# A change to a kernel

A Trainium2 kernel in raw Bass. Each change is traced through the code before it is run; then its result is given, and at the end why.

## The inputs

From the reference program:

~~~python
D_MODEL = 1024
BATCH = 1
SEQ = 256
DEPTH = 2
N_A_LAYERS = DEPTH // 2
N_B_LAYERS = DEPTH - N_A_LAYERS
PLE_DIM = 256
DN_ALPHA = (2.0 * DEPTH) ** 0.25
DN_BETA = (8.0 * DEPTH) ** -0.25
NORM_EPS = 1e-5
ML_HEADS = 8
ML_QK_DIM = D_MODEL // (2 * ML_HEADS)
ML_V_DIM = D_MODEL // ML_HEADS
ML_CHUNK = 64
ML_Q_END = ML_HEADS * ML_QK_DIM
ML_K_END = 2 * ML_HEADS * ML_QK_DIM
ML_V_END = ML_K_END + ML_HEADS * ML_V_DIM
ML_I_END = ML_V_END + ML_HEADS
ML_F_END = ML_I_END + ML_HEADS
ML_IN_COLS = ML_F_END + D_MODEL
MLA_HEADS = 8
MLA_NOPE_DIM = 128
MLA_ROPE_DIM = 64
MLA_V_DIM = 128
MLA_KV_RANK = 256
MLA_Q_RANK = 384
ROPE_THETA = 10000.0
ATTN_BLOCK = 128
PEER_HEADS = 8
PEER_N_KEYS = 128
PEER_N_EXPERTS = PEER_N_KEYS * PEER_N_KEYS
PEER_KEY_DIM = 256
PEER_HALF = PEER_KEY_DIM // 2
PEER_TOPK = 16
PEER_BLOCK = 128
DEPTH_2 = 1
RET_HEADS = 4
RET_QK_DIM = 128
RET_V_DIM = 256
RET_CHUNK = 128
RET_QK_W = RET_HEADS * RET_QK_DIM
RET_V_W = RET_HEADS * RET_V_DIM
def setup_inputs(seed=0):
    out = dict(first_inputs(seed))
    for name, value in second_inputs(seed + 1).items():
        if name != "x":
            out[name + "_2"] = value
    return out
def setup_inputs(seed=0):
    import zlib
    import numpy as np
    out = dict(_drawn_inputs(seed))
    spreads = {}
    factors = {'kv_norm_g': 4.924, 'b_q_norm_g': 6.532, 'na_rel_bias_2': 8.0, 'ffn2_post_norm_2': 3.654}
    for name, (base, spread) in spreads.items():
        noise = np.random.default_rng([zlib.crc32(name.encode()), seed]).standard_normal(out[name].shape)
        drawn = base * np.exp(spread * noise) if base else spread * noise
        out[name] = __import__('jax').numpy.asarray(drawn.astype(out[name].dtype))
    for name, factor in factors.items():
        out[name] = (out[name] * factor).astype(out[name].dtype)
    return out
~~~

## The kernel

This version passes the check below. Parts that the changes do not touch are left out, as marked.

~~~python
from contextlib import ExitStack
import numpy as np
import concourse.bass as bass
from concourse import mybir
P = 128
D = 1024
T = 256
TB = T // P
KC = D // P
RING = 4
BODY = 8
F32 = mybir.dt.float32
# ... lines 13 to 20 left out
LAYERS = 2
DN_ALPHA = (2.0 * LAYERS) ** 0.25
NORM_EPS = 1e-5
RMS_EPS = 1e-6
BIG = 1e30
LOWEST = -3.0e38
ROUND = 12582912.0
TWO_PI_A = 6.28125
TWO_PI_B = float(np.float32(2 * np.pi - 6.28125))
PI_BELOW = 3.1415925
H8 = 8
ML_SCALE = 64 ** -0.5
GATE_ROWS = [slice(0, H8), slice(32, 32 + H8)]
GATE_WIDTH = 32 + H8
KV_RANK, ROPE, Q_RANK = 256, 64, 384
LATENTS = KV_RANK + ROPE + Q_RANK
MLA_SCALE = (128 + 64) ** -0.5
TOPK = 16
EXPERT_TILES = 128
GROUP = 4
GROUPS = T // GROUP
LOOPED_U = 48
FIRST_GROUP = 52
# ... lines 44 to 50 stand in the diff
FF_TILES = 2816 // P
PEER_TILES = [("wq", 16), ("keys", 2), ("u", EXPERT_TILES), ("v", EXPERT_TILES), ("ple_proj", 2), ("ple_gate", 8)]
STREAM = (
    [("a_qk", 8), ("a_v", 8), ("a_og", 8), ("a_out", 8)]
    + [(f"{n}0", k) for n, k in PEER_TILES]
    + [("kv_q_down", 8), ("uq_rope", 3), ("up_k", 2), ("up_v", 2), ("uq_nope", 3), ("b_out", 8)]
# ... lines 57 to 68 stand in the diff
    for name, n in items:
        out[name] = at
        at += n
    return out
def attention_order(name, first, last):
    heads = H8 if name != "ret" else RET_H
    out = [((name, s, 0), 1) for s in first]
    for h in range(heads):
        if h + 1 < heads:
            out += [((name, s, h + 1), 1) for s in first]
        out += [((name, s, h), 1) for s in last]
    return out
def spaced_order(name):
    out = [((name, "scores", 0), 1)]
    for h in range(H8):
        out += [((name, "scores", h + 1), 1)] if h + 1 < H8 else []
        out += [((name, "out", h - 1), 1)] if h else []
        out += [((name, "probs", h), 1)]
    return out + [((name, "out", H8 - 1), 1)]
def peer_slots(layer):
    return [(f"wq{layer}", 16), (f"scores{layer}", 8), (f"u{layer}", EXPERT_TILES + GROUPS)]
def u_slot(layer, j):
    return SLOT[f"u{layer}"] + j + min(max(j - FIRST_GROUP, 0), GROUPS)
# ... lines 92 to 99 left out
SLOT_ORDER = (
    [("gates", 1), ("a_qk", 8), ("gate_cols", 1)]
    + attention_order("ml", ["decay", "scores"], ["out"])
    + turn("ml_out") + turn("ln0_0") + peer_slots(0) + turn("ln0_1") + turn("x1")
    + [("latents", 3), ("up_k", 8), ("uq_nope", 8), ("rope", 2)]
    + attention_order("mla", ["scores"], ["probs", "out"])
    + turn("ln1_0") + peer_slots(1) + turn("ln1_1")
    + turn("rms1") + [("ffn1", 2 * FF_TILES)] + turn("rms2") + [("nqk", 8)] + turn("rqk")
    + spaced_order("na") + attention_order("ret", ["scores"], ["out"])
    + turn("ret") + turn("merged") + turn("rms3") + [("ffn2", 2 * FF_TILES)]
)
TILE = starts(STREAM)
SPLIT_STAGES = {"a_qk", "a_v", "a_og", "a_out", "b_out", "wq0", "u0", "v0", "ple_gate0", "kv_q_down", "wq1", "u1", "v1", "ple_gate1", "ffn1_in", "ffn1_out",
                "rqk", "rv", "rg", "nqk", "nv", "g_ret", "g_na", "ret_out", "mix_out", "ffn2_in", "ffn2_out"}
PART_TURNS = ["ml_out", "ln0_0", "ln0_1", "x1", "ln1_0", "ln1_1", "rms1", "rms2", "ret", "merged", "rms3"]
# ... lines 115 to 127 left out
SLOT = starts(SLOT_ORDER)
# ... lines 129 to 131 left out
def program(nc, a, out):
    with ExitStack() as ctx:
# ... lines 134 to 148 left out
        ident = sbuf("ident", [P, P])
# ... lines 150 to 166 left out
        def acc_rows(tb):
            return ps[:, 2 * tb:2 * tb + 2, :].rearrange("p a b -> p (a b)")
        def bank(s):
            return ps[:, 4 + s % 4, :]
# ... lines 171 to 207 left out
        acc_moved = sem("acc_moved")
# ... lines 209 to 269 left out
        def take_high(act, name, j, turns=0):
            i = TILE[name] + j
            tile_here(act, i, turns * (BODY // RING))
            part_free(act, i, turns)
            nc.scalar.copy(part(w_hi, i)[:, used(name)], tile(i)[:, used(name)]).then_inc(tiles_hi, 1)
# ... lines 275 to 277 left out
        def take_low(eng, name, j, turns=0):
            i, n = TILE[name] + j, SPLIT[name] + j
            eng.wait_ge(tiles_hi, turns * BODY + n + 1)
            at = used(name)
            eng.tensor_tensor(part(w_lo, i)[:, at], tile(i)[:, at], part(w_hi, i)[:, at], ALU.subtract
                              ).then_inc(tiles_low[LOW[n][0]], 1)
        def slot_free(pe, s, turns=0):
            if s >= 4:
                pe.wait_ge(slot_moved[s % 4], turns + s // 4)
        def slot_here(eng, s, turns=0):
            eng.wait_ge(slot_full[s % 4], turns + s // 4 + 1)
        def moved(eng, s, n=1):
            for k in range(max(s, s + n - 4), s + n):
                eng.wait_ge(slot_moved[k % 4], k // 4 + 1)
        def full(ins, s):
            return ins.then_inc(slot_full[s % 4], 1)
        def free(ins, s):
            return ins.then_inc(slot_moved[s % 4], 1)
        def acc_here(eng, name, tb=TB - 1):
            eng.wait_ge(acc_full, TB * ACC[name] + tb + 1)
        def acc_gone(eng, name):
            eng.wait_ge(acc_moved, TB * ACC[name] + TB)
        def acc_free(pe, name, tb):
            if ACC[name]:
                pe.wait_ge(acc_moved, TB * (ACC[name] - 1) + tb + 1)
# ... lines 303 to 314 left out
        ml_qk = buf(0, KC, T)
# ... lines 316 to 321 left out
        ml_rows = buf(9 * BK, 14, T)
        ml_sel = buf(15 * BK, H8, P)
        ml_gate_w = buf(12 * BK, KC, GATE_WIDTH)
        ml_bias = buf(12 * BK + 512, 1)
        ml_mask = buf(12 * BK + 640, P)
# ... lines 327 to 369 left out
        sig_ret = buf(9 * BK, TB, D)
        sig_na = buf(10 * BK, TB, D)
# ... lines 372 to 376 left out
        na_oT = buf(14 * BK, 4, T)
# ... lines 378 to 381 left out
        merged = buf(0, TB, D)
        merged_tmp = buf(BK, TB, D)
        GAIN_ML, GAIN_KV, GAIN_Q, GAIN_FFN1, GAIN_MIX, GAIN_FFN2 = 0, 8, 10, 13, 21, 29
        CONSTS = [(ident[:], "ident"), (iota[:], "iota"), (ml_sel[0:H8], "ml_sel"), (ml_mask, "ml_mask"),
# ... lines 386 to 421 left out
        def _(pool):
# ... lines 423 to 432 left out
            def load_p(layer):
                moved(pool, group_slot(layer, GROUPS - 1))
                pool.dma_start(pT, a[f"p{layer}"]).then_inc(p_in, 16)
            def experts(layer):
                name = f"u{layer}"
                for j in range(BODY):
                    take_low(pool, name, j)
                with pool.Fori(1, LOOPED_U // BODY, 1) as turns:
                    for j in range(BODY):
                        take_low(pool, name, j, turns)
                for j in range(LOOPED_U, EXPERT_TILES):
                    if low_on_pool(name, j):
                        take_low(pool, name, j)
# ... lines 446 to 464 left out
            pool.wait_ge(turn_ready, 2 * TURN["rms1"] + 2)
# ... lines 466 to 470 left out
            for dst, name in ((ret_cos, "ret_cos"), (ret_sin, "ret_sin"), (na_colmask, "na_colmask"),
                              (ret_logit, "ret_logit"), (ret_up, "ret_up"), (ret_down, "ret_down")):
                src = a[name] if name != "ret_logit" else a[name].to_broadcast([P, 2 * RET_H])
                pool.dma_start(dst, src).then_inc(mix_in, 16)
# ... lines 475 to 477 left out
        def _(pe):
            def begins_tile(mm):
                mm.then_inc(tiles_begun, 1)
            def to_acc(name, lhs, n, width=D):
                halves = [(f, min(512, width - 512 * f)) for f in range((width + 511) // 512)]
                for k in range(n):
                    i = TILE[name] + k
                    tile_here(pe, i)
                    for tb in range(TB):
                        if k == 0:
                            acc_free(pe, name, tb)
                        for f, cnt in halves:
                            mm = nc.tensor.matmul(acc[:, 2 * tb + f, 0:cnt], lhs(k, tb),
                                                  tile(i)[:, 512 * f:512 * f + cnt],
                                                  start=(k == 0), stop=(k == n - 1))
                            if tb == f == 0:
                                begins_tile(mm)
                mm.then_inc(acc_full, TB)
# ... lines 496 to 499 left out
            def split_tall(name, j, s, turns=0):
                i = TILE[name] + j
                hi_here(name, j, turns)
                slot_free(pe, s, turns * 2)
# ... lines 504 to 513 left out
                full(mm, s)
# ... lines 515 to 541 left out
            def turn_over(name, src, width=P):
                if name in FILLERS:
                    s = SLOT[f"turn_{name}"]
                    slot_free(pe, s)
                    for _ in range(FILLERS[name][0]):
                        nc.tensor.matmul(bank(s), zeros[:, 0:P], zeros[:], start=True, stop=True)
                for q in range(4):
# ... lines 549 to 551 left out
                    slot_free(pe, s)
                    for c in range(2):
                        for tb in range(TB):
                            at = (2 * q + c) * P
                            mm = nc.tensor.transpose(bank(s)[:, (2 * c + tb) * P:(2 * c + tb + 1) * P],
                                                     src[:, tb, at:at + P], ident[:])
                    full(mm, s)
# ... lines 559 to 562 left out
            def tokens(src):
                return lambda k, tb: src[:, k, tb * P:(tb + 1) * P]
            pe.wait_ge(xt_in, 16)
            pe.wait_ge(gate_w_in, 48)
            pe.wait_ge(zeros_set, 1)
            s = SLOT["gates"]
            for k in range(KC):
                mm = nc.tensor.matmul(bank(s)[0:GATE_WIDTH, 0:T], ml_gate_w[:, k, :], XT[:, k, :],
                                      start=(k == 0), stop=(k == KC - 1))
            full(mm, s)
            for j in range(8):
                if j == 0:
                    pe.wait_ge(xt_split, 1)
                split_tall("a_qk", j, SLOT["a_qk"] + j)
            split_to_acc("a_v")
            pe.wait_ge(consts_in, 16 * CONST_LOADS)
            pe.wait_ge(gates_scanned, 1)
            pe.wait_ge(floor_ready, 1)
            s = SLOT["gate_cols"]
            slot_free(pe, s)
            for c, row in ((0, 6), (2, 9)):
                for tb in range(TB):
                    mm = nc.tensor.matmul(bank(s)[:, (c + tb) * H8:(c + tb + 1) * H8],
                                          ml_rows[0:H8, row, tb * P:(tb + 1) * P], ident[0:H8, 0:H8],
# ... lines 587 to 605 stand in the diff
            ml_first(0)
            for h in range(H8):
                split_wide("a_og", h, (x_hi, x_lo), h, h == 0, h == H8 - 1)
                if h + 1 < H8:
                    ml_first(h + 1)
                moved(pe, SLOT[("ml", "scores", h)])
                s = SLOT[("ml", "out", h)]
                slot_free(pe, s)
                w = ml_p[:, h % 2]
                nc.tensor.matmul(bank(s)[:, 0:129], w[:, 0:P], ml_v[:, 0, h, :], start=True, stop=True)
                nc.tensor.matmul(bank(s)[:, T:T + 129], w[:, P:T], ml_v[:, 0, h, :], start=True, stop=False)
                full(nc.tensor.matmul(bank(s)[:, T:T + 129], w[:, T:T + P], ml_v[:, 1, h, :],
                                      start=False, stop=True), s)
            turn_over("ml_out", ml_hn)
            moved(pe, SLOT["turn_ml_out"], 4)
            split_to_acc("a_out")
            def peer(layer):
                turn_over(f"ln{layer}_0", X)
                moved(pe, SLOT[f"turn_ln{layer}_0"], 4)
                for j in range(16):
                    split_tall(f"wq{layer}", j, SLOT[f"wq{layer}"] + j)
                moved(pe, SLOT[f"wq{layer}"], 16)
                for half in range(2):
                    i = TILE[f"keys{layer}"] + half
                    tile_here(pe, i)
                    for tb in range(TB):
                        for g in range(2):
                            s = SLOT[f"scores{layer}"] + 4 * half + 2 * tb + g
                            slot_free(pe, s)
# ... lines 635 to 640 left out
                            full(mm, s)
# ... lines 642 to 648 left out
                for k, src in enumerate((route_index[0], FV, route_index[1])):
                    for tb in range(TB):
                        at = T * (k // 2) + tb * P
                        mm = nc.tensor.transpose(routes[:, k % 2, at:at + P], src[:, tb].rearrange("p h k -> p (h k)"),
                                                 ident[:])
                mm.then_inc(routes_here, 1)
                def gate_group(n):
                    s = group_slot(layer, n)
                    slot_free(pe, s)
# ... lines 658 to 662 left out
                    full(mm, s)
# ... lines 664 to 678 left out
                to_acc(f"ple_proj{layer}", tokens(pT), 2)
                turn_over(f"ln{layer}_1", X)
                moved(pe, SLOT[f"turn_ln{layer}_1"], 4)
# ... lines 682 to 684 left out
            moved(pe, SLOT["turn_x1"], 4)
            split_to_acc("kv_q_down", width=LATENTS)
            pe.wait_ge(latents_ready, 1)
            for q, parts in enumerate((((0, 0), (P, 1)), ((320, 0), (320 + P, 1)), ((320 + 2 * P, 0), (None, 1)))):
                s = SLOT["latents"] + q
                slot_free(pe, s)
                for at, c in parts:
                    for tb in range(TB):
                        src = latent[:, tb, at:at + P] if at is not None else \
                            rope_k2[:, tb].rearrange("p a b c -> p (a b c)")
                        mm = nc.tensor.transpose(bank(s)[:, (2 * c + tb) * P:(2 * c + tb + 1) * P], src, ident[:])
                full(mm, s)
            moved(pe, SLOT["latents"], 3)
            def up(name, lat, n):
                for k in range(n):
                    tile_here(pe, TILE[name] + k)
                for h in range(H8):
                    s = SLOT[name] + h
                    slot_free(pe, s)
# ... lines 704 to 711 left out
                    full(mm, s)
            to_acc("uq_rope", lambda k, tb: latT[:, 2 + k, tb * P:(tb + 1) * P], 3, width=512)
            up("up_k", 0, 2)
            to_acc("up_v", lambda k, tb: latT[:, k, tb * P:(tb + 1) * P], 2)
            up("uq_nope", 2, 3)
            pe.wait_ge(rope_ready, 1)
            for q in range(2):
                s = SLOT["rope"] + q
                slot_free(pe, s)
                for c in range(2):
                    for tb in range(TB):
                        src = q_rot[:, tb].rearrange("p a b c -> p (a b c)")[:, (2 * q + c) * P:(2 * q + c + 1) * P]
                        mm = nc.tensor.transpose(bank(s)[:, (2 * c + tb) * P:(2 * c + tb + 1) * P], src, ident[:])
                full(mm, s)
            def mla_scores(h):
                s = SLOT[("mla", "scores", h)]
                slot_free(pe, s)
# ... lines 729 to 733 left out
                for tb in range(TB):
                    nc.tensor.matmul(bank(s)[:, 2 * tb * P:2 * tb * P + P], ident[:], mla_mask[:],
# ... lines 736 to 740 left out
                full(mm, s)
            moved(pe, SLOT["up_k"], 8)
            moved(pe, SLOT["uq_nope"], 8)
            moved(pe, SLOT["rope"], 2)
# ... lines 745 to 747 left out
            def b_out_of(h):
                moved(pe, SLOT[("mla", "out", h)])
                split_wide("b_out", h, (x_hi, x_lo), h, h == 0, h == H8 - 1)
            for h in range(H8):
# ... lines 752 to 755 left out
                slot_free(pe, s)
                for k in range(3):
                    mm = nc.tensor.transpose(bank(s)[:, k * P:(k + 1) * P], mla_p[:, h % 2, k * P:(k + 1) * P],
                                             ident[:])
                full(mm, s)
                if h:
                    b_out_of(h - 1)
                moved(pe, s)
                s = SLOT[("mla", "out", h)]
                slot_free(pe, s)
                nc.tensor.matmul(bank(s)[:, 0:T], mla_v[:, 0, h * P:(h + 1) * P], mla_pT[:, h % 2, 0:T],
                                 start=True, stop=False)
                full(nc.tensor.matmul(bank(s)[:, P:T], mla_v[:, 1, h * P:(h + 1) * P], mla_pT[:, h % 2, T:T + P],
# ... lines 769 to 771 left out
            def ffn(n):
# ... lines 773 to 778 left out
                for j in range(FF_TILES):
                    moved(pe, sbase + 2 * j + 1)
                    split_wide(f"ffn{n}_out", j, (act_hi, act_lo), j, j == 0, j == FF_TILES - 1)
            turn_over("rms1", xn)
            moved(pe, SLOT["turn_rms1"], 4)
            ffn(1)
            turn_over("rms2", xn)
            moved(pe, SLOT["turn_rms2"], 4)
# ... lines 787 to 793 left out
            def na_scores(h):
                s = SLOT[("na", "scores", h)]
                slot_free(pe, s)
# ... lines 797 to 800 left out
                full(mm, s)
            def na_out(h):
                moved(pe, SLOT[("na", "probs", h)])
                s = SLOT[("na", "out", h)]
                slot_free(pe, s)
# ... lines 806 to 808 left out
                full(mm, s)
            moved(pe, SLOT["nqk"], 8)
            acc_gone(pe, "nv")
            na_scores(0)
            for h in range(H8):
                if h + 1 < H8:
                    na_scores(h + 1)
                if h:
                    na_out(h - 1)
                split_wide("g_ret", h, (x_hi, x_lo), h, h == 0, h == KC - 1)
                pe.wait_ge(probs_ready, H8 + h + 1)
                s = SLOT[("na", "probs", h)]
                slot_free(pe, s)
                for m in range(TB):
                    for tb in range(TB):
                        mm = nc.tensor.transpose(bank(s)[:, (2 * m + tb) * P:(2 * m + tb + 1) * P],
                                                 na_s[:, h % 2, tb * T + m * P:tb * T + (m + 1) * P], ident[:])
                full(mm, s)
            na_out(H8 - 1)
            def ret_scores(h):
                s = SLOT[("ret", "scores", h)]
                slot_free(pe, s)
                for m in range(TB):
                    mm = nc.tensor.matmul(bank(s)[:, m * T:(m + 1) * T], rqkT[:, RET_H + h, m * P:(m + 1) * P],
                                          rqkT[:, h, :], start=True, stop=True)
                full(mm, s)
            moved(pe, SLOT["turn_rqk"], 4)
            acc_gone(pe, "rv")
            ret_scores(0)
            for h in range(RET_H):
                split_wide("g_na", 2 * h, (x_hi, x_lo), 2 * h, h == 0, False)
                if h + 1 < RET_H:
                    ret_scores(h + 1)
                split_wide("g_na", 2 * h + 1, (x_hi, x_lo), 2 * h + 1, False, h == RET_H - 1)
                moved(pe, SLOT[("ret", "scores", h)])
                s = SLOT[("ret", "out", h)]
                slot_free(pe, s)
                for tb in range(TB):
                    for m in range(TB):
                        at = m * T + tb * P
# ... lines 849 to 859 stand in the diff
            turn_over("rms3", xn)
            moved(pe, SLOT["turn_rms3"], 4)
            ffn(2)
        @block.scalar
        def _(act):
            step = Steps(act, act_step)
            sqrts = [0]
            S = nc.scalar
            def sqrt_table():
                S.activation(spare[:], ident[:, 0:1], ACT.Sqrt)
            def square_roots(n):
                sqrts[0] += 1
                act.wait_ge(sqrt_wanted, sqrts[0])
                S.activation(col[:, 1, 0:n], col[:, 0, 0:n], ACT.Sqrt).then_inc(sqrt_done, 1)
            def turned(name, dst, gain=None):
                for q in range(2):
                    s = SLOT[f"turn_{name}"] + q
                    slot_here(act, s)
                    if gain is None:
                        free(S.copy(dst[:, 2 * q:2 * q + 2, :].rearrange("p a b -> p (a b)"), bank(s)), s)
                    else:
                        for c in range(2):
                            k = 2 * q + c
                            ins = S.mul(dst[:, k, :], bank(s)[:, c * T:(c + 1) * T], cols[:, gain + k:gain + k + 1])
# ... lines 884 to 897 left out
            def highs(name, first, last, following=None):
                for j in range(first, last):
                    take_high(act, name, j)
                if following:
                    take_high(act, following, 0)
            def split_from_slots(name, dst, n, first=1, following=None):
                for j in range(first, n + 2):
                    if j < n:
                        take_high(act, name, j)
                    elif j == n and following:
                        take_high(act, following, 0)
                    if j >= 2:
                        s = SLOT[name] + j - 2
                        slot_here(act, s)
                        free(S.copy(dst[:, j - 2, :], bank(s)[:, 0:T]), s)
            def from_slots(name, dst, n):
                for j in range(n):
                    s = SLOT[name] + j
                    slot_here(act, s)
                    free(S.copy(dst[:, j, :], bank(s)[:, 0:T]), s)
            def from_acc(name, dst, func, width=D):
                for tb in range(TB):
                    acc_here(act, name, tb)
                    S.activation(dst(tb), acc_rows(tb)[:, 0:width], func).then_inc(acc_moved, 1)
# ... lines 922 to 925 left out
            for dst, name in CONSTS:
                act.dma_start(dst, a[name]).then_inc(consts_in, 16)
            def log_sigmoid_part(dst, src, tmp):
# ... lines 929 to 932 left out
                return S.activation(dst, tmp, ACT.Ln, bias=1.0)
            act.wait_ge(xt_in, 16)
            S.copy(x_hi[:], XT).then_inc(x_hi_ready, 1)
            highs("a_qk", 0, 2)
            act.wait_ge(gates_split, 1)
            log_sigmoid_part(ml_rows[0:H8, 2, :], ml_rows[0:H8, 1, :], ml_rows[0:H8, 3, :]).then_inc(gates_log, 1)
            split_from_slots("a_qk", ml_qk, 8, first=2, following="a_v")
            act.dma_start(X[:], a["x"]).then_inc(x_in, 16)
            highs("a_v", 1, 8, following="a_og")
            for tb in range(TB):
                acc_here(act, "a_v", tb)
                S.copy(ml_v[:, tb, :, 0:P], acc_rows(tb).rearrange("p (h n) -> p h n", h=H8)).then_inc(acc_moved, 1)
            act.wait_ge(gates_scanned, 1)
            S.activation(ml_rows[0:H8, 9, :], ml_rows[0:H8, 8, :], ACT.Exp, scale=-1.0).then_inc(floor_ready, 1)
            act.wait_ge(gate_cols_ready, 1)
            def ml_decay(h):
                s = SLOT[("ml", "decay", h)]
                slot_here(act, s)
                if h >= 2:
                    moved(act, SLOT[("ml", "scores", h - 2)])
# ... lines 953 to 959 left out
            for h in range(H8):
                if h + 1 < H8:
                    take_high(act, "a_og", h + 1)
                    ml_decay(h + 1)
                s = SLOT[("ml", "out", h)]
                slot_here(act, s)
                free(S.copy(ml_raw[:, :, h, :], bank(s).rearrange("p (t n) -> p t n", t=TB)[:, :, 0:129]), s)
            from_acc("a_og", lambda tb: ml_sig[:, tb, :], ACT.Sigmoid)
            act.wait_ge(consts_in, 16 * CONST_LOADS)
            sqrt_table()
            square_roots(16)
            take_high(act, "a_out", 0)
            turned_parts("ml_out", GAIN_ML)
            highs("a_out", 1, 8)
            square_roots(2)
            def peer(layer):
                take_high(act, f"wq{layer}", 0)
                turned_parts(f"ln{layer}_0")
                split_from_slots(f"wq{layer}", peer_q, 16)
                highs(f"u{layer}", 0, 2)
                for half in range(2):
                    for tb in range(TB):
                        for g in range(2):
                            s = SLOT[f"scores{layer}"] + 4 * half + 2 * tb + g
# ... lines 984 to 1014 left out
                for j in range(2, BODY):
                    take_high(act, f"u{layer}", j)
                    experts(j - 2)
                with act.Fori(1, EXPS_AT // BODY, 1) as turns:
                    for j in range(BODY):
                        take_high(act, f"u{layer}", j, turns)
# ... lines 1021 to 1023 left out
                for j in range(EXPS_AT, EXPERT_TILES):
                    take_high(act, f"u{layer}", j)
# ... lines 1026 to 1033 left out
                take_high(act, f"v{layer}", 0)
# ... lines 1035 to 1042 left out
                with act.Fori(0, EXPERT_TILES // BODY - 1, 1) as turns:
                    for j in range(BODY):
                        take_high(act, f"v{layer}", j + 1, turns)
                        stage(j + 2, turns)
                act.wait_ge(tiles_gated, tiles_with_gates(layer, EXPERT_TILES - 1))
                for j in range(EXPERT_TILES - BODY + 1, EXPERT_TILES):
                    take_high(act, f"v{layer}", j)
# ... lines 1050 to 1052 left out
                take_high(act, f"ple_gate{layer}", 0)
                from_acc(f"ple_proj{layer}", lambda tb: ple_side[:, tb, :], ACT.Copy)
                turned_parts(f"ln{layer}_1")
                highs(f"ple_gate{layer}", 1, 8, following=AFTER_PEER[layer])
                from_acc(f"ple_gate{layer}", lambda tb: ple_sig[:, tb, :], ACT.Sigmoid)
# ... lines 1058 to 1063 left out
            highs("kv_q_down", 1, 8)
# ... lines 1065 to 1067 left out
            sqrt_table()
            acc_here(act, "kv_q_down")
            for tb in range(TB):
                step(S.copy(latent[:, tb, :], acc_rows(tb)[:, 0:LATENTS]))
            step.wait()
            act.sem_inc(latents_here, 1)
            for tb in range(TB):
                for k, (lo, hi) in enumerate(((0, KV_RANK), (KV_RANK + ROPE, LATENTS))):
                    step.wait()
                    step(S.activation(sq_junk[:, 0:hi - lo], acc_rows(tb)[:, lo:hi], ACT.Square,
# ... lines 1078 to 1080 left out
            act.sem_inc(acc_moved, TB)
# ... lines 1082 to 1093 left out
            for tb in range(TB):
                acc_here(act, "uq_rope", tb)
                ins = S.copy(q_rope[:, tb].rearrange("p a h c -> p h a c"),
                             acc_rows(tb)[:, 0:512].rearrange("p (h a c) -> p h a c", h=H8, a=2))
                ins.then_inc(acc_moved, 1)
            from_slots("up_k", k_nope, 8)
            from_acc("up_v", lambda tb: mla_v[:, tb, :], ACT.Copy)
# ... lines 1101 to 1105 left out
            def exponents(name, n, h, dst, parts, scale):
                act.wait_ge(maxima_ready, n + h + 1)
                for tb, (lo, hi) in enumerate(parts):
                    src = bank(SLOT[(name, "scores", h)]) if name == "mla" else na_s[:, h % 2]
                    step(S.activation(dst[:, h % 2, lo:hi], src[:, lo:hi], ACT.Exp, scale=scale,
# ... lines 1111 to 1114 left out
            def probs_over(name, h, dst, width):
                s = SLOT[(name, "probs", h)]
                slot_here(act, s)
                free(S.copy(dst[:, h % 2, :], bank(s)[:, 0:width]), s)
            highs("b_out", 0, 2)
            exponents("mla", 0, 0, mla_p, ((0, P), (P, P + T)), MLA_SCALE)
            for h in range(H8):
                probs_over("mla", h, mla_pT, 384)
                if h >= 2:
                    take_high(act, "b_out", h)
# ... lines 1125 to 1138 left out
            def ffn(n):
                base, looped = SLOT[f"ffn{n}"], 2 * FF_TILES // BODY
                def gate(j, turns=0):
# ... lines 1142 to 1146 left out
                def pair(j, turns=0):
                    take_high(act, f"ffn{n}_in", 2 * j + 1, turns)
                    gate(j, turns)
                    take_high(act, f"ffn{n}_in", 2 * j + 2, turns)
# ... lines 1151 to 1155 left out
                highs(f"ffn{n}_out", 1, FF_TILES, following="rqk" if n == 1 else None)
            def post_norm(name):
                sqrt_table()
                rms_of(lambda tb: (acc_full, TB * ACC[name] + tb + 1), acc_rows)
                square_roots(2)
            sqrt_table()
            rms_of(lambda tb: (turn_ready, 2 * TURN["x2"] + 2), lambda tb: X[:, tb, :])
            square_roots(2)
            turned_parts("rms1", GAIN_FFN1)
            ffn(1)
            post_norm("ffn1_out")
            rms_of(lambda tb: (x_rows, tb + 1), lambda tb: X[:, tb, :])
            square_roots(2)
            turned_parts("rms2", GAIN_MIX)
            act.wait_ge(mix_in, 16 * 6)
            highs("rqk", 1, 4)
            log_sigmoid_part(ret_lg[:, 1, :], ret_logit, ret_lg[:, 0, :]).then_inc(logits_ready, 1)
            highs("rqk", 4, 8, following="rv")
            from_acc("rqk", lambda tb: rqk[:, tb].rearrange("p h a b -> p (h a b)"), ACT.Copy)
            highs("rv", 1, 8, following="rg")
            from_acc("rv", lambda tb: ret_v[:, tb, :], ACT.Copy)
            highs("rg", 1, 8, following="nqk")
            from_acc("rg", lambda tb: ret_g[:, tb, :], ACT.Silu)
            split_from_slots("nqk", na_qk, 8, following="nv")
            turned("rqk", rqkT)
            highs("nv", 1, 4, following="g_ret")
            from_acc("nv", lambda tb: na_v[:, tb, :], ACT.Copy, width=512)
            def na_out(h):
                s = SLOT[("na", "out", h)]
                slot_here(act, s)
                free(S.copy(na_oT[head_rows(h), h // 2, :], bank(s)[head_rows(h), 0:T]), s)
            exponents("na", H8, 0, na_s, ((0, T), (T, 2 * T)), 1.0)
            for h in range(H8):
                if h:
                    na_out(h - 1)
                if h + 1 < H8:
                    take_high(act, "g_ret", h + 1)
                    exponents("na", H8, h + 1, na_s, ((0, T), (T, 2 * T)), 1.0)
                else:
                    take_high(act, "g_na", 0)
                probs_over("na", h, na_pT, 512)
            from_acc("g_ret", lambda tb: sig_ret[:, tb, :], ACT.Sigmoid)
            na_out(H8 - 1)
            def ret_decay(h):
                act.wait_ge(decay_wanted, h + 1)
                S.activation(ret_d[:, h % 2, :], ret_d[:, h % 2, :], ACT.Exp).then_inc(decay_ready, 1)
            ret_decay(0)
            for h in range(RET_H):
                if h + 1 < RET_H:
# ... lines 1205 to 1211 stand in the diff
                step(S.copy(ret_y[:, :, h, :], bank(s).rearrange("p (t n) -> p t n", t=TB)))
                for tb in range(TB):
                    step.wait()
                    step(S.activation(ret_junk, bank(s)[:, tb * T:(tb + 1) * T], ACT.Square,
                                      accum_out=col[:, 3, RET_H * tb + h:RET_H * tb + h + 1]))
# ... lines 1217 to 1227 stand in the diff
            post_norm("mix_out")
            rms_of(lambda tb: (x_rows, TB + tb + 1), lambda tb: X[:, tb, :])
            square_roots(2)
            turned_parts("rms3", GAIN_FFN2)
            ffn(2)
            post_norm("ffn2_out")
        @block.vector
        def _(dve):
            step = Steps(dve, dve_step)
            counts = {"sqrt": 0, "rows": 0, "sums": 0}
            V = nc.vector
            def tt(out, x, y, op):
                step(V.tensor_tensor(out, x, y, op))
            def ts(out, x, s1, s2, op0, op1=None):
                step(V.tensor_scalar(out, x, s1, s2, op0, op1) if op1 is not None
                     else V.tensor_scalar(out, x, s1, None, op0))
            def stt(out, x, s, y, op0, op1):
                step(V.scalar_tensor_tensor(out=out, in0=x, scalar=s, in1=y, op0=op0, op1=op1))
            def wait():
                step.wait()
            def by_halves(op):
                for f in range(2):
# ... lines 1250 to 1261 left out
            def turned(name, dst, gain=None):
                for q in range(2, 4):
                    s = SLOT[f"turn_{name}"] + q
                    slot_here(dve, s)
                    if gain is None:
                        free(V.tensor_copy(dst[:, 2 * q:2 * q + 2, :].rearrange("p a b -> p (a b)"), bank(s)), s)
                    else:
                        for c in range(2):
                            k = 2 * q + c
                            ins = V.tensor_scalar(dst[:, k, :], bank(s)[:, c * T:(c + 1) * T],
# ... lines 1272 to 1275 left out
            def turned_parts(name, gain=None):
                for q in range(4):
                    s = SLOT[f"turn_{name}"] + q
                    dve.wait_ge(x_hi_ready, 4 * PART_TURNS.index(name) + q + 2)
                    if gain is None:
                        c = slice(2 * q, 2 * q + 2)
                        ins = V.tensor_tensor(x_lo[:, c, :], bank(s).rearrange("p (a b) -> p a b", a=2),
                                              x_hi[:, c, :], ALU.subtract)
                    else:
                        for c in range(2):
                            k = 2 * q + c
                            ins = V.scalar_tensor_tensor(out=x_lo[:, k, :], in0=bank(s)[:, c * T:(c + 1) * T],
# ... lines 1288 to 1290 left out
            def lows(name, first, last, following=None):
                for j in range(first, last):
                    take_low(dve, name, j)
                if following:
                    take_low(dve, following, 0)
# ... lines 1296 to 1298 left out
            def acc_moved_up_to(name, tb):
                dve.wait_ge(acc_moved, TB * ACC[name] + tb + 1)
            def layer_norm(name):
                for tb in range(TB):
                    acc_here(dve, name, tb)
                    V.scalar_tensor_tensor(out=X[:, tb, :], in0=X[:, tb, :], scalar=DN_ALPHA, in1=acc_rows(tb),
                                           op0=ALU.mult, op1=ALU.add).then_inc(acc_moved, 1)
                    acc_moved_up_to(name, tb)
# ... lines 1307 to 1330 left out
            def post_norm(name, weight):
                mean_square_roots(TB, D, RMS_EPS)
                rows_here()
                for tb in range(TB):
                    stt(post_tmp[:, tb, :], acc_rows(tb), col[:, 1, tb:tb + 1], rows[:, 0, :], ALU.mult, ALU.mult)
                wait()
                dve.sem_inc(acc_moved, TB)
# ... lines 1338 to 1345 left out
            lows("a_qk", 0, 2)
            s = SLOT["gates"]
            slot_here(dve, s)
            R = lambda k: ml_rows[0:H8, k, :]
# ... lines 1350 to 1356 left out
            lows("a_qk", 2, 3)
# ... lines 1358 to 1363 left out
            lows("a_qk", 3, 5)
# ... lines 1365 to 1368 left out
            lows("a_qk", 5, 7)
# ... lines 1370 to 1373 left out
            lows("a_qk", 7, 8)
            lows("a_v", 0, 8, following="a_og")
# ... lines 1376 to 1381 left out
            def weighted_scores(h):
                s = SLOT[("ml", "scores", h)]
                slot_here(dve, s)
                moved(dve, SLOT[("ml", "decay", h)])
                if h >= 2:
                    slot_here(dve, SLOT[("ml", "out", h - 2)])
                free(V.scalar_tensor_tensor(out=ml_p[:, h % 2, :], in0=bank(s)[:, 0:384], scalar=ML_SCALE,
                                            in1=ml_w[:, h % 2, :], op0=ALU.mult, op1=ALU.mult), s)
            def head_stats(h):
                moved(dve, SLOT[("ml", "out", h)])
# ... lines 1392 to 1401 left out
            for h in range(H8):
                if h + 1 < H8:
                    take_low(dve, "a_og", h + 1)
# ... lines 1405 to 1428 left out
            take_low(dve, "a_out", 0)
            turned_parts("ml_out", GAIN_ML)
            lows("a_out", 1, 8)
# ... lines 1432 to 1496 left out
            def peer(layer):
                take_low(dve, f"wq{layer}", 0)
                turned_parts(f"ln{layer}_0")
                lows(f"wq{layer}", 1, 16)
                moved(dve, SLOT[f"scores{layer}"], 8)
# ... lines 1502 to 1505 left out
                def rows_of(n):
                    if n >= 2:
                        slot_here(dve, group_slot(layer, n - 2))
                    tokens = slice(GROUP * n, GROUP * n + GROUP)
                    over = lambda v: v[:, :, None].to_broadcast([P, GROUP, P])
                    tt(gated_rows[:, n % 2], iota[:, None, :].to_broadcast([P, GROUP, P]),
                       over(routes[:, 0, tokens]), ALU.is_equal)
                    wait()
                    V.tensor_tensor(gated_rows[:, n % 2], gated_rows[:, n % 2], over(routes[:, 1, tokens]), ALU.mult
# ... lines 1515 to 1527 left out
                for j in range(FIRST_GROUP, EXPERT_TILES):
                    n = j - FIRST_GROUP
                    if not low_on_pool(f"u{layer}", j):
                        take_low(dve, f"u{layer}", j)
# ... lines 1532 to 1537 left out
                take_low(dve, f"v{layer}", 0)
# ... lines 1539 to 1546 left out
                with dve.Fori(0, EXPERT_TILES // BODY - 1, 1) as turns:
                    for j in range(BODY):
                        take_low(dve, f"v{layer}", j + 1, turns)
                        stage(j + 2, turns)
                for j in range(EXPERT_TILES - BODY + 1, EXPERT_TILES):
                    take_low(dve, f"v{layer}", j)
# ... lines 1553 to 1555 left out
                take_low(dve, f"ple_gate{layer}", 0)
                turned_parts(f"ln{layer}_1")
                lows(f"ple_gate{layer}", 1, 8, following=AFTER_PEER[layer])
                for tb in range(TB):
                    dve.wait_ge(acc_moved, TB * ACC[f"ple_gate{layer}"] + tb + 1)
# ... lines 1561 to 1565 left out
            lows("kv_q_down", 1, 4)
# ... lines 1567 to 1591 left out
            lows("kv_q_down", 4, 8)
# ... lines 1593 to 1647 left out
            def mla_max(h):
                s = SLOT[("mla", "scores", h)]
# ... lines 1650 to 1654 left out
            lows("b_out", 0, 2)
            mla_max(0)
            for h in range(H8):
                normalise(0, h, mla_p, parts)
                dve.sem_inc(slot_moved[SLOT[("mla", "scores", h)] % 4], 1)
                if h + 1 < H8:
                    mla_max(h + 1)
                if h >= 2:
                    take_low(dve, "b_out", h)
# ... lines 1664 to 1668 left out
            def ffn(n):
# ... lines 1670 to 1684 left out
                def pair(j, turns=0):
                    take_low(dve, f"ffn{n}_in", 2 * j + 1, turns)
                    take_low(dve, f"ffn{n}_in", 2 * j + 2, turns)
# ... lines 1688 to 1693 left out
                lows(f"ffn{n}_out", 1, FF_TILES, following="rqk" if n == 1 else None)
            pre_norm()
            turned_parts("rms1", GAIN_FFN1)
            ffn(1)
            post_norm("ffn1_out", 0.5)
            pre_norm()
            turned_parts("rms2", GAIN_MIX)
            lows("rqk", 1, 5)
# ... lines 1702 to 1705 left out
            for tb in range(TB):
                v = na_bias[:, tb].rearrange("p h r c -> p (h r) c")
                tt(v, v, na_colmask[:, None, :].to_broadcast([P, 32, 64]), ALU.add)
                lows("rqk", 5 + 2 * tb, min(7 + 2 * tb, 8))
            wait()
            tt(ret_lg[:, 3, :], ret_lg[:, 2, :], ret_lg[:, 1, :], ALU.subtract)
            lows("rv", 0, 2)
            acc_gone(dve, "rqk")
            for tb in range(TB):
                bc = lambda v: v[:, None, :].to_broadcast([P, 2 * RET_H, 64])
                rotate(rqk_rot[:, tb, :, 0, :], rqk_rot[:, tb, :, 1, :], rqk[:, tb, :, 0, :], rqk[:, tb, :, 1, :],
                       bc(ret_cos[:, tb]), bc(ret_sin[:, tb]),
                       rot_tmp[:, 0, :].rearrange("p (h c) -> p h c", c=64),
                       pause=lambda n: take_low(dve, "rv", 2 + 3 * tb + n))
            wait()
            dve.sem_inc(turn_ready, 2)
            lows("rg", 0, 8)
            lows("nqk", 0, 8)
            take_low(dve, "nv", 0)
            turned("rqk", rqkT)
            lows("nv", 1, 4, following="g_ret")
            nparts = ((0, T), (T, 2 * T))
            def na_max(h):
                s = SLOT[("na", "scores", h)]
                slot_here(dve, s)
                if h >= 2:
                    slot_here(dve, SLOT[("na", "probs", h - 2)])
# ... lines 1733 to 1739 left out
            for h in range(H8):
                normalise(H8, h, na_s, nparts)
                if h + 1 < H8:
                    na_max(h + 1)
                    take_low(dve, "g_ret", h + 1)
                else:
                    take_low(dve, "g_na", 0)
            def ret_exponent(h):
                exponent = ret_d[:, h % 2, :]
                ts(exponent, ret_down, ret_lg[:, 3, RET_H + h:RET_H + h + 1], None, ALU.mult)
                wait()
                stt(exponent, ret_up, ret_lg[:, 3, h:h + 1], exponent, ALU.mult, ALU.add)
                wait()
                dve.sem_inc(decay_wanted, 1)
            ret_exponent(0)
            for h in range(RET_H):
                if h + 1 < RET_H:
                    ret_exponent(h + 1)
                s = SLOT[("ret", "scores", h)]
                slot_here(dve, s)
                dve.wait_ge(decay_ready, h + 1)
                if h >= 2:
                    slot_here(dve, SLOT[("ret", "out", h - 2)])
                step(V.scalar_tensor_tensor(out=ret_p[:, h % 2, :], in0=bank(s), scalar=RET_SCALE,
                                            in1=ret_d[:, h % 2, :], op0=ALU.mult, op1=ALU.mult))
                wait()
                dve.sem_inc(slot_moved[s % 4], 1)
                if h + 1 < RET_H:
                    lows("g_na", 2 * h + 1, 2 * h + 3)
                else:
                    lows("g_na", 2 * h + 1, 2 * h + 2, following="ret_out")
            mean_square_roots(2 * RET_H, T, RMS_EPS, src=3)
            acc_gone(dve, "rg")
            def gated_retention(tb, features):
                for h in range(features.start // T, features.stop // T):
                    k = RET_H * tb + h
# ... lines 1776 to 1788 stand in the diff
            lows("mix_out", 1, 8, following="ffn2_in")
            post_norm("mix_out", 1.0)
            pre_norm()
            turned_parts("rms3", GAIN_FFN2)
            ffn(2)
            post_norm("ffn2_out", 0.5)
def tall(w):
    n = w.shape[1] // P
    return np.ascontiguousarray(w.reshape(KC, P, n, P).transpose(2, 1, 0, 3)).reshape(n, P, D)
def wide(w):
    return np.ascontiguousarray(w.reshape(-1, P, w.shape[1]))
def by_feature(v):
    return np.ascontiguousarray(v.T.reshape(-1, P, v.shape[0]).transpose(1, 0, 2))
def by_token(v):
    return np.ascontiguousarray(np.swapaxes(v.reshape(TB, P, *v.shape[1:]), 0, 1))
def columns(v):
    return v.reshape(-1, P).T
def constants():
    f = np.float32
    q, k = np.arange(P)[None, :], np.arange(P)[:, None]
    pos = np.arange(T, dtype=f)
    ang = pos[:, None] * (f(1.0) / (f(10000.0) ** np.linspace(0.0, 1.0, 64, dtype=f)))[None, :]
# ... lines 1811 to 1816 left out
    return {
        "ident": np.eye(P, dtype=f),
        "iota": np.tile(np.arange(P, dtype=f), (P, 1)),
        "ml_sel": sel,
        "ml_mask": np.where(q < k, f(BIG), f(0.0)),
# ... lines 1822 to 1828 left out
def layout(i):
# ... lines 1830 to 1835 left out
    m = {
# ... lines 1837 to 1852 left out
        "g_ret": wide(wmix[:, 4608:5632]), "g_na": wide(wmix[:, 5632:6656]),
        "ret_out": wide(i["w_ret_out_2"][0]), "na_out": wide(i["w_na_out_2"][0]),
        "mix_out": wide(i["w_mix_out_2"][0]),
# ... lines 1856 to 1888 left out
~~~

## The check

Each version is built for the chip and then run in the instruction-level simulator with its race detector on. The run must end, and the outputs must be finite and agree with the reference within bounds. A version can fail by a data race, a semaphore race, a deadlock, NaN or inf, wrong values, a read of memory that it has not written, or a refusal by the build. The simulator fills memory that was never written with NaN and refuses most reads of bytes that still belong to an earlier tile. The race detector takes semaphore waits and drains, with what follows from them, as order. Queue order serves between TensorE's matmuls and transposes, except in the row-tile case below; on another engine it does not order a compute instruction's write after an earlier compute instruction's read, whatever the distance. It also counts as data races, when nothing orders them, two engines on one PSUM bank and 32-partition quadrant, reads included; two matmuls from different row tiles of one tiling mode into one bank and quadrant; and two Pool instructions in which different Q7 cores both read or both write the same 16 partitions, the cores being counted from each operand's start partition. A wait on an engine's compute instruction covers its earlier compute instructions. Most reads of SBUF or PSUM bytes last written under another tensor's name are refused, padding included.

## Change 1, to the kernel above

~~~diff
--- before.py
+++ after.py
@@ -44,7 +44,7 @@
 EXPS_AT = 40
 RET_H = 4
 FILLERS = {"ml_out": (24, "a_og"), "ln0_0": (28, "a_out"), "x1": (12, "ple_gate0"), "ln1_0": (28, "b_out"),
-           "rms1": (40, "ple_gate1"), "rms2": (40, "ffn1_out"), "merged": (8, "na_out"), "rms3": (40, "mix_out")}
+           "rms1": (40, "ple_gate1"), "rms2": (40, "ffn1_out"), "merged": (8, "ret_out"), "rms3": (40, "mix_out")}
 FILLERS_AFTER = 8
 RET_SCALE = 128 ** -0.5
 NA_SCALE = 64 ** -0.5
@@ -57,12 +57,12 @@
     + [(f"{n}1", k) for n, k in PEER_TILES]
     + [("ffn1_in", 2 * FF_TILES), ("ffn1_out", FF_TILES)]
     + [("rqk", 8), ("rv", 8), ("rg", 8), ("nqk", 8), ("nv", 4), ("g_ret", 8), ("g_na", 8)]
-    + [("ret_out", 8), ("na_out", 4), ("mix_out", 8)]
+    + [("na_out", 4), ("ret_out", 8), ("mix_out", 8)]
     + [("ffn2_in", 2 * FF_TILES), ("ffn2_out", FF_TILES)]
 )
 ACC_ORDER = ["a_v", "a_og", "a_out", "v0", "ple_proj0", "ple_gate0", "kv_q_down", "uq_rope", "up_v", "b_out",
              "v1", "ple_proj1", "ple_gate1", "ffn1_out", "rqk", "rv", "rg", "nv", "g_ret", "g_na",
-             "ret_out", "na_out", "mix_out", "ffn2_out"]
+             "na_out", "ret_out", "mix_out", "ffn2_out"]
 TURN_ORDER = ["ml_out", "ln0_0", "ln0_1", "x1", "ln1_0", "ln1_1", "x2", "rms1", "rms2", "rqk", "ret", "merged", "rms3"]
 def starts(items):
     out, at = {}, 0
@@ -587,19 +587,18 @@
                                           start=True, stop=True)
             full(mm, s)
             def ml_first(h):
-                s = SLOT[("ml", "decay", h)]
-                slot_free(pe, s)
-                nc.tensor.matmul(bank(s)[:, 0:T], ml_sel[0:H8, h, :], ml_rows[0:H8, 7, :], start=True, stop=False)
-                nc.tensor.matmul(bank(s)[:, 0:P], ident[:], ml_mask[:], start=False, stop=True)
-                nc.tensor.matmul(bank(s)[:, T:T + P], ml_sel[0:H8, h, :], ml_rows[0:H8, 7, P:T],
-                                 start=True, stop=False)
-                full(nc.tensor.matmul(bank(s)[:, T:T + P], ident[:], ml_mask[:], start=False, stop=True), s)
-                s = SLOT[("ml", "scores", h)]
-                slot_free(pe, s)
+                decay, scores = SLOT[("ml", "decay", h)], SLOT[("ml", "scores", h)]
+                slot_free(pe, decay)
+                nc.tensor.matmul(bank(decay)[:, 0:T], ml_sel[0:H8, h, :], ml_rows[0:H8, 7, :], start=True, stop=False)
+                nc.tensor.matmul(bank(decay)[:, T:T + P], ml_sel[0:H8, h, :], ml_rows[0:H8, 7, P:T],
+                                 start=False, stop=False)
+                slot_free(pe, scores)
                 r, q, k = head_rows(h), h // 2, 4 + h // 2
-                nc.tensor.matmul(bank(s)[:, 0:T], ml_qk[r, k, 0:P], ml_qk[r, q, :], start=True, stop=True)
-                full(nc.tensor.matmul(bank(s)[:, T:T + P], ml_qk[r, k, P:T], ml_qk[r, q, P:T],
-                                      start=True, stop=True), s)
+                nc.tensor.matmul(bank(scores)[:, 0:T], ml_qk[r, k, 0:P], ml_qk[r, q, :], start=True, stop=True)
+                full(nc.tensor.matmul(bank(scores)[:, T:T + P], ml_qk[r, k, P:T], ml_qk[r, q, P:T],
+                                      start=True, stop=True), scores)
+                nc.tensor.matmul(bank(decay)[:, 0:P], ident[:], ml_mask[:], start=False, stop=False)
+                full(nc.tensor.matmul(bank(decay)[:, T:T + P], ident[:], ml_mask[:], start=False, stop=True), decay)
             moved(pe, SLOT["a_qk"], 8)
             acc_gone(pe, "a_v")
             pe.wait_ge(ones_set, 1)
@@ -849,11 +848,11 @@
                         mm = nc.tensor.matmul(bank(s)[:, tb * T:(tb + 1) * T], ret_p[:, h % 2, at:at + P],
                                               ret_v[:, m, h * T:(h + 1) * T], start=(m == 0), stop=(m == 1))
                 full(mm, s)
+            moved(pe, SLOT[("na", "out", H8 - 1)])
+            to_acc("na_out", tokens(na_oT), 4)
             turn_over("ret", ret_y.rearrange("p t h n -> p t (h n)"))
             moved(pe, SLOT["turn_ret"], 4)
             split_to_acc("ret_out")
-            moved(pe, SLOT[("na", "out", H8 - 1)])
-            to_acc("na_out", tokens(na_oT), 4)
             turn_over("merged", merged)
             moved(pe, SLOT["turn_merged"], 4)
             split_to_acc("mix_out")
@@ -1205,7 +1204,6 @@
                     ret_decay(h + 1)
                     highs("g_na", 2 * h + 1, 2 * h + 3)
                 else:
-                    sqrt_table()
                     highs("g_na", 2 * h + 1, 2 * h + 2, following="ret_out")
                 s = SLOT[("ret", "out", h)]
                 slot_here(act, s)
@@ -1217,11 +1215,10 @@
                 step.wait()
                 act.sem_inc(slot_moved[s % 4], 1)
             act.sem_inc(sums_ready, 1)
+            from_acc("g_na", lambda tb: sig_na[:, tb, :], ACT.Sigmoid)
             square_roots(8)
-            from_acc("g_na", lambda tb: sig_na[:, tb, :], ACT.Sigmoid)
             turned_parts("ret")
             highs("ret_out", 1, 8)
-            acc_here(act, "na_out")
             take_high(act, "mix_out", 0)
             turned_parts("merged")
             highs("mix_out", 1, 8, following="ffn2_in")
@@ -1776,13 +1773,16 @@
                     stt(ret_y[:, tb, h, :], ret_y[:, tb, h, :], col[:, 1, k:k + 1],
                         ret_g[:, tb, h * T:(h + 1) * T], ALU.mult, ALU.mult)
             by_halves(gated_retention)
+            def gated_from(name, dst, gate):
+                for tb in range(TB):
+                    acc_here(dve, name, tb)
+                    V.tensor_tensor(dst[:, tb, :], gate[:, tb, :], acc_rows(tb), ALU.mult).then_inc(acc_moved, 1)
+            acc_moved_up_to("g_na", TB - 1)
+            gated_from("na_out", merged, sig_na)
             turned_parts("ret")
             lows("ret_out", 1, 8)
-            for name, dst, gate in (("ret_out", merged_tmp, sig_ret), ("na_out", merged, sig_na)):
-                for tb in range(TB):
-                    acc_here(dve, name, tb)
-                    V.tensor_tensor(dst[:, tb, :], gate[:, tb, :], acc_rows(tb), ALU.mult).then_inc(acc_moved, 1)
-            acc_moved_up_to("na_out", TB - 1)
+            gated_from("ret_out", merged_tmp, sig_ret)
+            acc_moved_up_to("ret_out", TB - 1)
             by_halves(lambda tb, at: tt(merged[:, tb, at], merged[:, tb, at], merged_tmp[:, tb, at], ALU.add))
             take_low(dve, "mix_out", 0)
             turned_parts("merged")
~~~

### Trace

1. The diff, hunk by hunk.
 - `FILLERS["merged"]` now names `ret_out` instead of `na_out`.
 - `STREAM`: the 4 tiles of `na_out` now lie between `g_na` (8) and `ret_out` (8). `ACC_ORDER` swaps the same two. `TILE` and `ACC` move.
 - `ml_first`: the decay bank gets one `start=True`, the mask matmuls come last, and the scores matmuls go in between. It touches `bank(decay)`, `bank(scores)` and the `slot_full` order.
 - PE: `to_acc("na_out", ...)` moves before `turn_over("ret", ...)`, with its wait on the last `na` out slot.
 - ACT: a `sqrt_table()` in the last retention head is removed, `from_acc("g_na", ...)` moves before `square_roots(8)`, and `acc_here(act, "na_out")` is removed.
 - DVE: `gated_from` handles `na_out` before `turned_parts("ret")` and `ret_out` after `lows("ret_out", 1, 8)`.

2. `ml_first`, PSUM flags. Does the second decay matmul, now `start=False`, add onto old data? The first one writes columns 0:256 of the bank with `start=True`. As the Trainium skill's PSUM page states, that clears the written-bits over the whole 2 KiB bank on the quadrants written. Columns 256:384 thus have clear bits and are overwritten. The two mask matmuls then find set bits and add. `bank(scores)` is another bank, and its `start=True` cannot clear the decay bits. The values are right.

3. `ml_first`, slots. `gates` is slot 0, `a_qk` 1 to 8, `gate_cols` 9. Then decay 0 = 10, scores 0 = 11, decay 1 = 12, scores 1 = 13, out 0 = 14, decay 2 = 15, scores 2 = 16.
 PE now waits for the scores slot while the decay group is open. Can that wait depend on the open decay? Scores 1 (13) needs slot 9, scores 2 (16) needs slot 12, which is decay 1, already signalled full in an earlier call. Scores 7 (31) needs slot 27, decay 6, likewise earlier.
 DVE's `weighted_scores` waits for scores and then for decay moved, so the reversed signalling does not trap it. This closes on `slot_free(pe, scores)` reaching only 4 slots back.

4. ACC numbers. Counting the new list: `a_v` 0, `ffn1_out` 13, `rqk` 14, `rv` 15, `rg` 16, `nv` 17, `g_ret` 18, `g_na` 19, `na_out` 20, `ret_out` 21, `mix_out` 22. PE's order (g_na, na_out, ret_out, mix_out) agrees. `acc_free(pe, "na_out", 0)` waits for `acc_moved >= 2 * 19 + 0 + 1 = 39`. Through `g_ret` the count is 38, so the 39th increment must be the first half of `g_na` being moved.
 The mover is ACT: `from_acc("g_na", lambda tb: sig_na[:, tb, :], ACT.Sigmoid)`.

5. Tiles. Let X = `TILE["na_out"]`, so `g_na` is X-8 to X-1, `na_out` X to X+3, and `ret_out` starts at X+4. The ring has `RING = 4`, and the wait `tile_here(act, i, turns * (BODY // RING))` advances two rounds per eight tiles, so tile X+4 occupies the place of tile X.
 Before the change `ret_out` 0 was tile X, which took the place of `g_na` 4 (X-4). Now it takes the place of `na_out` 0.
 The loader's own lines are left out. Reloading that place before PE has read `na_out` 0 would destroy its operand, so a correct loader holds the load until PE is past it. `na_out` is not in `SPLIT_STAGES`, so only PE's `to_acc` reads it, signalling `begins_tile(mm)`.

6. Who asks for `ret_out` 0 first? ACT, in the retention loop at h = 3: `highs("g_na", 2 * h + 1, 2 * h + 2, following="ret_out")`, that is `g_na` 7 and then `take_high(act, "ret_out", 0)`. Its first act is `tile_here(act, i, ...)` with i = X+4. This stands before `slot_here(act, s)` for out 3, before `sums_ready`, and before `from_acc("g_na", ...)`.

7. Does PE release tile X without ACT's help? Trace PE at h = 3.
 - `split_wide("g_na", 6, ...)` and `split_wide("g_na", 7, ...)` need highs 6 and 7. ACT takes high 7 just before the blocked request, and DVE takes low 7 before its own `following="ret_out"`.
 - `moved(pe, SLOT[("ret", "scores", 3)])` is met by DVE before its `lows`.
 - Out 3: with the retention slots ordered s0, s1, o0, s2, o1, s3, o2, o3, the slot four back is s2, already moved.
 - After the loop, `moved(pe, SLOT[("na", "out", H8 - 1)])` is met by ACT's `na_out(H8 - 1)` from before the loop.
 - `to_acc("na_out", ...)`: `tile_here(pe, X)` can be met, since that place held `g_na` 4, long used. Then `acc_free(pe, "na_out", 0)` wants 39 and stands at 38. No matmul of `na_out` has been issued, so `tiles_begun` does not move for it.

8. Is there another source of the 39th increment? On DVE, `gated_from("na_out", ...)` increments only after `acc_moved_up_to("g_na", TB - 1)`, a wait for 40. DVE is also held earlier: `take_low(dve, "ret_out", 0)` waits on `tiles_hi`, which ACT's blocked copy must raise. Nothing else moves `g_na`.
 The ring closes: ACT waits for tile X+4, its load waits for PE to use tile X, PE waits for `acc_moved` 39, and ACT raises that only after the tile wait.

9. Test the finding against neighbouring stages: does the same lookahead work elsewhere? `take_high(act, f"ple_gate{layer}", 0)` before `from_acc(f"ple_proj{layer}", ...)` skips an unsplit stage of 2 tiles, so it reuses the place of a `v` tile. `highs(f"u{layer}", 0, 2)` skips 2 tiles of `keys` and reuses `wq` places. `b_out` is taken after `from_acc("up_v", ...)`. Only here does the skip equal the ring, 4 tiles. The old code had `acc_here(act, "na_out")` before `take_high(act, "mix_out", 0)`, which crosses the same 4 tiles.

10. Remaining places. Removing `sqrt_table()` takes away only a write of `spare`. The removed `acc_here` matches the move of `na_out` ahead of `ret_out`, since `mix_out` now follows `ret_out` directly in the stream. `merged = buf(0, ...)` is written earlier now, while retention data may still be live. The retention buffers that may lie at that address are in left-out lines, so aliasing there stays open, but execution does not reach it. The `FILLERS` entry names the last accumulation before `merged`, consistent with the new order.

11. Weighing. The decay regrouping holds. The wait cycle among ACT, the tile load and PE follows from program order and counts, so it is met on every schedule and before the new `merged` writes. The remaining doubt is the unseen loader. A loader that did not wait would overwrite `na_out` 0 unread. The forecast is a deadlock at the end of the retention loop, ACT standing at the first `ret_out` tile.

Verdict before the run: it deadlocks (chance of passing: 4 in 100).

### Result

The version deadlocked.

~~~text
DeadlockException: Deadlock detected!
simulate(): machine quiescent with 48 timeline(s) still parked — deadlock:
  core 0 I-12755: parked on SemWait { wait: SyncWait { sync_type: semaphore, id: 124, ant_name: Some("acc_moved"), wait_mode: sem_ge_imm, wait_value: Some(39), wait_reg: None }, receive_overhead_ns: 29 }
  core 0 I-1298: parked on SemWait { wait: SyncWait { sync_type: semaphore, id: 114, ant_name: Some("tiles_begun"), wait_mode: sem_ge_imm, wait_value: Some(746), wait_reg: None }, receive_overhead_ns: 0 }
  core 0 I-17875: parked on SemWait { wait: SyncWait { sync_type: semaphore, id: 110, ant_name: Some("tile_landed0"), wait_mode: sem_ge_imm, wait_value: Some(3008), wait_reg: None }, receive_overhead_ns: 8 }
[cut]
~~~

## Trying a fix

Steps 6 to 8 found it. `acc_moved` 39 is the wait of `na_out`. With `TILE["na_out"]` = 744, `tile_landed0` 3008 = 16 * 188 is tile 748, `ret_out` 0, and `tiles_begun` 746 needs tiles 744 and 745 begun. ACT must move `g_na` before its first `ret_out` high.

~~~diff
--- before.py
+++ after.py
@@ -1205,5 +1205,5 @@
                     highs("g_na", 2 * h + 1, 2 * h + 3)
                 else:
-                    highs("g_na", 2 * h + 1, 2 * h + 2, following="ret_out")
+                    highs("g_na", 2 * h + 1, 2 * h + 2)
                 s = SLOT[("ret", "out", h)]
                 slot_here(act, s)
@@ -1217,4 +1217,5 @@
             act.sem_inc(sums_ready, 1)
             from_acc("g_na", lambda tb: sig_na[:, tb, :], ACT.Sigmoid)
+            take_high(act, "ret_out", 0)
             square_roots(8)
             turned_parts("ret")
~~~

`from_acc("g_na", ...)` needs only high and low 7 of `g_na`, so `acc_moved` reaches 40, PE begins tiles 744 and 745, and tile 748 can load. The high still precedes `square_roots(8)`, whose request on DVE follows `take_low` of `ret_out` 0, and the order of `tiles_hi` stays. The remaining risk is the earlier write of `merged` at `buf(0, ...)`: retention data still to be read there would give a race or wrong values. Chance of passing: 77 in 100.

The patched version passed the check.

The run confirms the order on ACT; as simulated, not on a chip, the early write of `merged` raised no fault. The patch cures the fault without an added wait, and gives up only the copy of `ret_out` 0 ahead of `from_acc("g_na", ...)`. The forecast's "needs only high and low 7" is false: ACT also waits for retention out 3. Reading the tile waits rested on left-out loader lines.

## Why change 1 failed

A request that waits for a ring place must not stand before the move by which the same engine lets PE use the tile in that place. The rule follows from the printed waits and `RING = 4`. Before the change `ret_out` followed `g_na` directly, so its first tile wanted the place of `g_na` 4, which is freed without ACT's move. The same semaphore waits would hang a chip; not run there.

The trace in hindsight. Steps 5 to 8 decided it, with the loader's lines inferred. The likely loader condition asks for a little more than step 7's 39: `na_out` 1 begins only after both halves of `na_out` 0, and the second half waits for 40. `from_acc("g_na", ...)` supplies both increments.

Step 9's "Only here does the skip equal the ring, 4 tiles" holds by count for unsplit stages, but the size of the skip does not decide alone. `kv_q_down` is followed by `uq_rope` 3, `up_k` 2, `up_v` 2 and `uq_nope` 3, so `b_out` skips 10 tiles; it is asked for after ACT's moves. `ple_gate` 0 is asked for before ACT moves `ple_proj`, and works because its skip of 2 tiles makes it wait only for `v` tiles. The fault needs both: a skip long enough that the load waits for a skipped tile, and a request that ACT makes before the move PE needs for that tile.

Step 10's doubt over `merged` aliasing was open; the patched version keeps that early write and passes. DVE's early `take_low` of `ret_out` 0 could stay, since in the patched version ACT's copy waits for nothing that DVE does after it.

To carry over. When a stage is moved ahead of another in a tile ring, check each early request for the later stage's tiles: PE must be able to use the tile that it displaces, and to begin the next one where the loader waits for that, without a move that can come only after the request.
